# A change to a kernel

A Trainium2 kernel in Tile. Each change is traced through the code before it is run; then its result is given, and at the end why.

## The inputs

From the reference program:

~~~python
D_MODEL = 1024
BATCH = 1
SEQ = 256
DEPTH = 1
HEAD_DIM = 64
N_ATTN_HEADS = (D_MODEL // 2) // HEAD_DIM
ATTN_WIDTH = N_ATTN_HEADS * HEAD_DIM
MOBA_BLOCK = 256
MOBA_TOPK = 3
Q_CHUNK = 128
SGU_WIDTH = D_MODEL // 2
N_SGU_GROUPS = 8
SGU_GROUP_DIM = SGU_WIDTH // N_SGU_GROUPS
SGU_CHUNK = 128
D_FF = 4 * D_MODEL
N_MOD = 6
IN_WIDTH = 3 * ATTN_WIDTH + 2 * SGU_WIDTH + 2 * D_MODEL
EPS = 1e-6
_first_inputs = first_inputs
_narrow_inputs = first_inputs
DEPTH_2 = 2
GRID_W = 64
CTX_LEN = 256
MLA_HEADS = 8
Q_LORA = 256
KV_LORA = 128
QK_NOPE = 64
QK_ROPE = 32
V_HEAD = 64
QK_HEAD = QK_NOPE + QK_ROPE
ROPE_BASE = 10000.0
Q_BLOCK = 128
FNET_GROUPS = 4
FNET_GROUP_DIM = 64
FNET_C = FNET_GROUPS * FNET_GROUP_DIM
CONV_C = 256
CONV_W = 31
N_BRANCH = 3
PEER_HEADS = 8
N_KEYS = 128
N_EXPERTS = N_KEYS * N_KEYS
D_KEY = 128
PEER_TOPK = 16
PEER_CHUNK = 128
KV_IN = KV_LORA + QK_ROPE
REST_SPLITS = [Q_LORA, Q_LORA + FNET_C, Q_LORA + FNET_C + 2 * CONV_C]
def setup_inputs(seed=0):
    out = dict(first_inputs(seed))
    for name, value in second_inputs(seed + 1).items():
        if name != "x":
            out[name + "_2"] = value
    return out
def setup_inputs(seed=0):
    import zlib
    import numpy as np
    out = dict(_drawn_inputs(seed))
    spreads = {}
    factors = {'ctx_2': 8.0,
     'c_ctx_2': 8.0,
     'b_mod_2': 8.0,
     'g_norm1_2': 8.0,
     'g_ckv_2': 8.0,
     'w_ukv_2': 4.322,
     'g_cq_2': 8.0,
     'w_uq_2': 8.0,
     'g_qn_2': 8.0,
     'g_kn_2': 8.0,
     'b_dw_2': 8.0,
     'g_cln_2': 8.0,
     'b_cln_2': 8.0,
     'wb_attn_2': 4.219,
     'g_norm2_2': 8.0,
     'w_query_2': 3.843,
     'sub_keys_2': 3.848,
     'u_tab_2': 4.317,
     'v_tab_2': 3.868}
    for name, (base, spread) in spreads.items():
        noise = np.random.default_rng([zlib.crc32(name.encode()), seed]).standard_normal(out[name].shape)
        drawn = base * np.exp(spread * noise) if base else spread * noise
        out[name] = jnp.asarray(drawn.astype(out[name].dtype))
    for name, factor in factors.items():
        out[name] = (out[name] * factor).astype(out[name].dtype)
    return out
~~~

## The kernel

This version passes the check below. Parts that the changes do not touch are left out, as marked.

~~~python
import copy
from contextlib import contextmanager
import numpy as np
import concourse.bass as bass
import concourse.tile as tile
from concourse import mybir
F32 = mybir.dt.float32
FR = mybir.dt.float32r
BF = mybir.dt.bfloat16
HF = mybir.dt.float16
I32 = mybir.dt.int32
U32 = mybir.dt.uint32
AF = mybir.ActivationFunctionType
OP = mybir.AluOpType
AX = mybir.AxisListType
PSUM = bass.MemoryType.PSUM
D = 1024
T = 256
EPS = 1e-6
NEG = -1.0e30
NPICK = 128
# ... lines 22 to 37 stand in the diff
    return v.T
def _chunks(w, nk, cw):
    K, N = w.shape
    a = w.reshape(K // (128 * nk), nk, 128, N // cw, cw).transpose(3, 0, 2, 1, 4)
    return np.ascontiguousarray(a.reshape(N // cw, K // (128 * nk), 128, nk * cw))
def _dft():
    s = np.arange(256)
    ang = 2.0 * np.pi * ((s[:, None] * s[None, :]) % 256) / 256.0
    ct = np.cos(ang) / 16.0
    st = -np.sin(ang) / 16.0
    d = np.arange(64)
    a2 = 2.0 * np.pi * ((d[:, None] * d[None, :]) % 64) / 64.0
    bd = np.zeros((128, 256))
    for b in range(2):
        bd[b * 64:b * 64 + 64, b * 64:b * 64 + 64] = np.cos(a2) / 8.0
        bd[b * 64:b * 64 + 64, 128 + b * 64:128 + b * 64 + 64] = np.sin(a2) / 8.0
    tt = np.stack([ct, st], 1).reshape(2, 128, 2, 256).transpose(1, 0, 2, 3).reshape(128, 1024)
    return np.concatenate([bd, tt], 1)
def _rope():
    t = np.arange(256)
    row, col = t // 64, t % 64
    inv = (np.float32(10000.0) ** (-np.arange(0, 16, 2, dtype=np.float32) / np.float32(16))).astype(np.float32)
    ar = row[:, None].astype(np.float32) * inv
    ac = col[:, None].astype(np.float32) * inv
    ang = np.concatenate([ar, ar, ac, ac], 1).astype(np.float64)
    cos, sin = np.cos(ang), np.sin(ang)
# ... lines 64 to 77 left out
def _layout(inp):
    f = {k: np.asarray(v) for k, v in inp.items()}
    a = {"cst": _consts()}
    a["xT"] = np.ascontiguousarray(f["x"][0].T.reshape(8, 128, T).transpose(1, 0, 2).reshape(128, -1))
# ... lines 82 to 93 left out
    add("b_ada", _cols(f["b_ada"][0]))
# ... lines 95 to 127 left out
    for l in range(2):
# ... lines 129 to 132 left out
        a["w_in" + s] = _chunks(w, 4, 256)
        a["w_ukv" + s] = _chunks(f["w_ukv_2"][l], 1, 512)
        a["w_uq" + s] = _chunks(f["w_uq_2"][l], 2, 384)
        a["wb_attn" + s] = _chunks(f["wb_attn_2"][l], 4, 256)
        a["wb_fc" + s] = np.ascontiguousarray(np.concatenate(
            [_chunks(f["wb_fnet_2"][l], 2, 256), _chunks(f["wb_conv_2"][l], 2, 256)], 3))
        a["w_out" + s] = _chunks(f["w_out_2"][l], 4, 256)
        a["w_query" + s] = _chunks(f["w_query_2"][l], 4, 256)
        sk = f["sub_keys_2"][l]
        k = np.zeros((128, 8, 256), np.float32)
        for p in range(2):
            k[p * 64:p * 64 + 64, :, p * 128:p * 128 + 128] = sk[:, p].transpose(2, 0, 1)
        a["keys" + s] = np.ascontiguousarray(k.reshape(128, 2, 1024).transpose(1, 0, 2))
        u = f["u_tab_2"][l]
        if l in GATHER:
            a["u" + s] = u
        a["uT" + s] = np.ascontiguousarray(
            u.reshape(128, 128, 8, 128).transpose(0, 3, 2, 1).reshape(128, 128, 1024))
        a["v" + s] = f["v_tab_2"][l]
    return a
class Net:
    def __init__(self, nc, tc, A, wp, cst, pp):
        self.nc, self.tc, self.A = nc, tc, A
        self.wp, self.cp, self.pp, self.sb = wp, cst, pp, None
        self.side = "left"
        self.roles = {"ps": (pp, "ps", 2), "pt": (pp, "pg", 1), "po": (pp, "ps", 2), "mods": (pp, "gacc", 1)}
# ... lines 159 to 201 stand in the diff
    def weave(self, a, b):
        wait, rate = self.weaving
        credit = 0.0
        for n, step in enumerate(a):
            yield step
            if n + 1 >= wait and b is not None and self.ready():
                credit += rate
                while credit >= 1.0 and b is not None:
                    credit -= 1.0
                    got = next(b, "end")
                    if got == "end":
                        b = None
                    else:
                        yield got
# ... lines 216 to 222 stand in the diff
            self.after(ins, self.mark)
    def after(self, ins, earlier):
        self.tc.add_manual_dep(ins.ins, earlier.name, mybir.DependencyInfo(
            mybir.DependencyClass.Sync, mybir.DependencyReason.DATA), reason="pace")
    def tile(self, shape, dt=F32, tag=None, bufs=1):
        return self.sb.tile(shape, dt, name=tag, tag=tag, bufs=bufs)
    @contextmanager
    def scope(self, name):
        old = self.sb
        with self.tc.tile_pool(name=name, bufs=1, side=self.side, reuse_waits="tile") as p:
            self.sb = p
            yield p
        self.sb = old
    @contextmanager
    def psum(self, name):
        with self.tc.tile_pool(name=name, bufs=1, space=PSUM, reuse_waits="tile") as p:
            yield p
    def ps(self, shape=(128, 512), role="ps"):
        p, tag, n = self.roles.get(role, self.roles["ps"])
        return p.tile(list(shape), F32, name=tag, tag=tag, bufs=n)
    def mt(self):
        return self.tile([128, 512], F32, tag="mt", bufs=self.mts)
    def col(self, name, i=0, n=1, rows=128):
        p, w = COLS[name]
        return self.cols[:rows, p + i:p + i + n]
    def setup(self):
        nc, A = self.nc, self.A
        self.cols = self.cp.tile([128, A["cols"].shape[1]], F32, name="cols")
        self.cst = self.cp.tile([128, C_N], F32, name="cst")
        nrow = A["rows"].shape[0]
        self.rows = self.cp.tile([128, nrow], F32, name="rows")
        self.xT = self.cp.tile([128, 8, T], F32, name="xT")
# ... lines 255 to 258 left out
        nc.scalar.dma_start(self.xT.rearrange("p a b -> p (a b)"), A["xT"])
        r = A["rows"]
        nc.scalar.dma_start(self.rows, bass.AP(tensor=r.tensor, offset=r.offset, ap=[[0, 128], [1, nrow]]))
# ... lines 262 to 270 left out
        self.eye32 = self.cp.tile([128, 32, 32], BF, name="eye32")
        nc.vector.tensor_tensor(self.eye32, self.bc(io[:, :32], 1, [128, 32, 32]),
                                self.bc(io[:, :32], 2, [128, 32, 32]), op=OP.is_equal)
    @staticmethod
    def bc(ap, axis, shape):
        v = ap.rearrange("p (o a) -> p o a", o=1) if axis == 1 else ap.rearrange("p (a o) -> p a o", o=1)
        return v.to_broadcast(shape)
    def wload(self, ap, n=1024):
        t = self.wp.tile([128, 1024], F32, name="w", tag="w", bufs=WB[0])
        self.nc.sync.dma_start(t[:, :n], ap)
        return t
    def wload_a(self, ap, n):
        if not self.ahead:
            return self.wload(ap, n)
        t = self.tile([128, 768], F32, tag="wa", bufs=2)
        self.nc.sync.dma_start(t[:, :n], ap)
        return t
    def wsplit(self, ap, n=1024, lo_eng=None):
        nc = self.nc
        w = self.wload(ap, n)
        hi = self.wp.tile([128, 1024], FR, name="wh", tag="wh", bufs=WB[1])
        lo = self.wp.tile([128, 1024], FR, name="wl", tag="wl", bufs=WB[2])
        self.step = nc.scalar.activation(hi[:, :n], w[:, :n], AF.Copy)
        self.turn += 1
        eng = lo_eng or (nc.gpsimd if self.low[self.turn % len(self.low)] == "P" else nc.vector)
        bg = self.ahead_mods
# ... lines 297 to 303 stand in the diff
        mm = self.nc.tensor.matmul
        mm(out, a[0], b[0], start=start, stop=False, skip_group_check=True)
        mm(out, a[0], b[1], start=False, stop=False, skip_group_check=True)
        mm(out, a[1], b[0], start=False, stop=stop, skip_group_check=True)
    def mm_feat(self, ps, ap, src, k0, nk, first, last, off=0, n=1024):
        hl = ap if isinstance(ap, tuple) else self.wsplit(ap, n)
        hv, lv = [z[:, off:off + nk * 256].rearrange("p (k c) -> p k c", k=nk) for z in hl]
        for j in range(2):
            s = slice(j * 128, j * 128 + 128)
            for k in range(nk):
                self.mm3(ps[:, j * 256:j * 256 + 256], (hv[:, k, s], lv[:, k, s]),
                         (src[0][:, k0 + k, :], src[1][:, k0 + k, :]), first and j == 0 and k == 0,
                         last and j == 1 and k == nk - 1)
    def proj_feat(self, w, src, nk):
        ps = self.ps()
        nb = w.shape[0]
        for b in range(nb):
            self.mm_feat(ps, w[b], src, b * nk, nk, b == 0, b == nb - 1)
            yield self.step
        return ps
    def proj_tok(self, w, hT):
        ps = self.ps()
        for b in range(2):
            hi, lo = self.wsplit(w[b])
            hv, lv = [z.rearrange("p (k c) -> p k c", k=4) for z in (hi, lo)]
            for tt in range(2):
# ... lines 330 to 333 left out
            yield self.step
        return ps
    def mods_start(self, name, cname, M):
# ... lines 337 to 339 left out
        nc.scalar.activation(ca[:, :, 0:M], self.col(cname, 0, 8 * M).rearrange("p (k m) -> p k m", m=M), AF.Silu)
    def mods(self, w, bias, ca, M, g):
        nc = self.nc
        out = self.cp.tile([128, M, 16], F32, name=f"mod_{bias}{g}")
        bp = COLS[bias][0]
        ps = self.ps(role="mods")
        for k in range(8):
            t = [self.wload(w[k, :, 2 * g + h, :]) for h in range(2)]
            for h in (1, 0):
                for i in range(2):
                    j = 2 * h + i
                    mul = nc.tensor.matmul(ps[32 * j:32 * j + 32, :], ca[:, k, :], t[h][:, i * 512:i * 512 + 512],
                                           start=(k == 0), stop=(k == 7), skip_group_check=True,
                                           tile_position=(0, 32 * j))
            yield None
        r = self.wp.tile([128, 1024], F32, name="w", tag="w", bufs=WB[0])[:, 0:512]
        nc.scalar.activation(r, ps, AF.Copy)
        p2 = self.ps(role="mods")
        for b in range(4):
            nc.tensor.transpose(p2[:, b * 128:b * 128 + 128], r[:, b * 128:b * 128 + 128], self.ident)
        pv = p2.rearrange("p (b j m) -> p j b m", b=4, j=4)
        bv = self.cols[:, bp + g * 16:bp + g * 16 + 16].rearrange("p (j b) -> p j b", j=4)
        for m in range(M):
            nc.vector.tensor_tensor(out[:, m, :].rearrange("p (j b) -> p j b", j=4), pv[:, :, :, m], bv, op=OP.add)
        self.M[bias, g] = out
    def vectors(self):
        for l, g in ((0, 0), ("a", 0), (0, 1), (0, 2), ("a", 1), ("a", 2), (1, 0), (1, 1), (1, 2)):
            if l == "a":
                yield from self.mods(self.A["w_ada"], "b_ada", self.ca["c"], 1, g)
            else:
                yield from self.mods(self.A[f"w_mod{l}"], f"b_mod{l}", self.ca["c2"], 2, g)
    def mod(self, l, g, m):
        key = ("b_ada" if l == "a" else f"b_mod{l}", g)
        while key not in self.M:
            yield next(self.ahead_mods["steps"])
        v = self.M[key][:, m, :]
        return v[:, 0:8], v[:, 8:16]
    def gs(self, scale, g):
        t = self.cp.tile([128, 8], F32, name="gs" + g)
        self.nc.vector.scalar_tensor_tensor(t, scale, 1.0, self.col(g, 0, 8), op0=OP.add, op1=OP.mult)
        return t
    def rsqrt(self, r, v, t):
        nc = self.nc
        nc.vector.tensor_scalar(r.bitcast(I32), v.bitcast(I32), -0.5, 1597463007.0, op0=OP.mult, op1=OP.add)
        for _ in range(3):
            nc.vector.tensor_tensor(t, r, r, op=OP.mult)
            nc.vector.scalar_tensor_tensor(t, t, -0.5, v, op0=OP.mult, op1=OP.mult)
            nc.vector.scalar_tensor_tensor(r, t, 1.5, r, op0=OP.add, op1=OP.mult)
    def rstd_b(self, x, nk, n):
        nc = self.nc
        ps = self.ps()
        for i in range(nk // 2):
            sq = self.mt().rearrange("p (a b) -> p a b", a=2)
            nc.scalar.activation(sq, x[:, 2 * i:2 * i + 2, :], AF.Square)
            for tt in range(2):
                for j in range(2):
                    nc.tensor.matmul(ps[:, tt:tt + 1], sq[:, j, tt * 128:tt * 128 + 128], self.ones[n][:, 0:1],
                                     start=(i + j + tt == 0), stop=(2 * i + j + tt == nk), skip_group_check=True)
        w = self.tile([128, 4, 2], F32, tag="rstd", bufs=2)
# ... lines 399 to 406 left out
    def split_tile(self, tag, nk, bufs=1):
# ... lines 408 to 425 left out
    def resid(self, x, ps, f, gate, xin=None):
        old = x[:, 2 * f:2 * f + 2, :]
        if xin is not None:
# ... lines 429 to 431 left out
        for j in range(2):
            k = 2 * f + j
            self.nc.vector.scalar_tensor_tensor(x[:, k, :], ps[:, j * 256:j * 256 + 256], gate[:, k:k + 1],
# ... lines 435 to 443 left out
    def block1(self):
        with self.scope("b1m"):
            yield from self.block1_mix(self.xT)
    def block1_mix(self, x):
        nc, A = self.nc, self.A
        shift, scale = yield from self.mod("a", 0, 0)
        hT = self.norm_mod(x, self.gs(scale, "g_mix"), shift)
        W = A["w_in"]
# ... lines 452 to 466 left out
        for c in range(4):
            pg = yield from self.proj_feat(W[14 + c], hT, 4)
            sg = self.mt()
            nc.scalar.activation(sg, pg, AF.Sigmoid)
# ... lines 471 to 480 left out
        gate = (yield from self.mod("a", 1, 0))[0]
# ... lines 482 to 489 left out
        for c in range(4):
            self.resid(x, (yield from self.proj_feat(A["w_out"][c], m, 4)), c, gate, A["xT"])
    def block1_ffn(self):
        with self.scope("b1f"), self.psum("acc") as pool:
            yield from self._block1_ffn(self.xT, pool)
    def _block1_ffn(self, x, pool):
        nc, A = self.nc, self.A
        shift = (yield from self.mod("a", 1, 0))[1]
        scale, gate = yield from self.mod("a", 2, 0)
        hT = self.norm_mod(x, self.gs(scale, "g_ffn"), shift)
        acc = pool.tile([128, 8, T], F32, name="acc")
        ps = yield from self.proj_feat(A["w_ff1"][0], hT, 4)
        for i in range(16):
# ... lines 503 to 509 left out
            for j in range(2):
# ... lines 511 to 515 left out
                yield self.step
        self.add_acc(x, acc, gate)
# ... lines 518 to 535 left out
    def attn1(self, qk, v, oT):
# ... lines 537 to 550 left out
        for h in range(8):
# ... lines 552 to 560 left out
            vc, r = slice(h * 64, h * 64 + 64), slice(h % 2 * 64, h % 2 * 64 + 64)
            nc.tensor.matmul(po[r, :], v[:, 0, vc], pT[:, 0:256], start=True, stop=False, skip_group_check=True)
            nc.tensor.matmul(po[r, 128:256], v[:, 1, vc], pT[:, 256:384], start=False, stop=True,
# ... lines 564 to 576 left out
    def sgu(self, u, vs, yT):
# ... lines 578 to 585 left out
        for e in range(2):
            nc.scalar.dma_start(bs[e * 64:e * 64 + 64], bass.AP(
                tensor=b.tensor, offset=b.offset + e * 128, ap=[[0, 64], [256, 4], [1, 128]]))
        gr = self.flat(sg[:, 6:8, :])
        g = A["g_sgu"]
        nc.scalar.dma_start(gr, bass.AP(tensor=g.tensor, offset=g.offset, ap=[[0, 128], [1, 512]]))
# ... lines 592 to 636 left out
    def head_rstd(self, ps, w, ws, st, extra):
# ... lines 638 to 641 left out
        if extra is not None:
            nc.vector.tensor_scalar(st, st, extra, None, op0=OP.add)
        self.rstd_of(st, 96)
    def latent(self, l, kps, qps):
# ... lines 646 to 648 left out
        for tt in range(2):
# ... lines 650 to 652 left out
            if qps is not None:
# ... lines 654 to 657 left out
        if qps is not None:
# ... lines 659 to 662 left out
        cT = self.tile([128, 3 if qps is not None else 1, T], F32, tag="cnT")
        for f in range(3 if qps is not None else 1):
# ... lines 665 to 670 left out
    def four_keys(self, l, lat, rope, hh, kT, v):
# ... lines 672 to 675 left out
        for tt in range(2):
            yield None
            k96 = self.tile([128, 4, 96], F32, tag="k96", bufs=self.dbl)
# ... lines 679 to 694 left out
    def four_queries(self, l, lat, rope, hh, qT):
# ... lines 696 to 699 left out
        for tt in range(2):
            yield None
            q96 = self.tile([128, 4, 96], F32, tag="k96", bufs=self.dbl)
# ... lines 703 to 716 left out
    def heads_T(self, src, dst, t0, g):
# ... lines 718 to 720 left out
        self.nc.vector.tensor_scalar(dst[0:96, :, t0:t0 + 128], pt[0:96].rearrange("p (h t) -> p h t", h=4), g,
                                     None, op0=OP.mult)
    def attend(self, qT, keys, oT, hh):
        nc = self.nc
        nk = 2 * len(keys)
        for p2 in range(2):
            hp = 2 * hh + p2
            po_t = self.ps((128, T), "po")
            for e in range(2):
# ... lines 730 to 732 left out
                for qt in range(2):
                    ps = self.ps((128, nk * 128), "sc")
                    for i, (kT, _) in enumerate(keys):
# ... lines 736 to 745 left out
                for b in range(nk):
                    nc.tensor.matmul(po_t[r, :], keys[b // 2][1][:, b % 2, h, :], pT[:, b, :], start=(b == 0),
# ... lines 748 to 751 left out
    def fourier(self, zf, fT):
# ... lines 753 to 755 left out
        ab = [self.mt().rearrange("p (a b) -> p a b", a=2) for _ in range(2)]
# ... lines 757 to 762 left out
        ps = self.ps()
# ... lines 764 to 795 left out
    def keys_only(self, l, x, m, kc, vc):
        with self.scope("keys"):
            shift, scale = yield from self.mod(l, 0, m)
# ... lines 799 to 803 left out
            for hh in range(2):
                yield from self.four_keys(l, lat, None, hh, kc[:, 4 * hh:4 * hh + 4, :], vc[:, :, 4 * hh:4 * hh + 4, :])
    def mixer(self, l, x, m, given, own, xin=None):
        with self.scope("mix"):
            yield from self._mixer(l, x, m, given, own, xin)
    def _mixer(self, l, x, m, given, own, xin):
        nc, A, s = self.nc, self.A, str(l)
        shift, scale = yield from self.mod(l, 0, m)
        hT = self.norm_mod(x, self.gs(scale, "g_norm1" + s), shift)
        W = A["w_in" + s]
# ... lines 814 to 833 left out
        m32 = x if xin is not None else self.tile([128, 8, T], F32, tag="m32")
        oT = self.split_tile("o", 4)
        def attention():
            kc, vc = given()
            for hh in range(2):
                hs = slice(4 * hh, 4 * hh + 4)
                qT = self.tile([128, 4, T], F32, tag="q4", bufs=self.hbufs)
                if own:
                    kx = self.tile([128, 4, T], F32, tag="k4", bufs=self.hbufs)
                    vx = self.tile([128, 2, 4, 64], F32, tag="v4", bufs=self.hbufs)
                    keys = [(kc[:, hs, :], vc[:, :, hs, :]), (kx, vx)]
                else:
                    keys = [(kc[:, hs, :], vc[:, :, hs, :])]
                yield from self.four_keys(l, lat, rope, hh, *keys[-1])
                yield from self.four_queries(l, lat, rope, hh, qT)
                yield from self.attend(qT, keys, oT, hh)
        def branches():
            for c in range(4):
                self.act_pair(sig, c, (yield from self.proj_feat(W[5 + c], hT, 4)), AF.Sigmoid)
            for g in range(2):
# ... lines 854 to 858 left out
                for c in range(4):
# ... lines 860 to 869 left out
                    yield self.step
        yield from self.weave(branches(), attention())
        gate = (yield from self.mod(l, 1, m))[0]
# ... lines 873 to 880 left out
        for c in range(4):
            self.resid(x, (yield from self.proj_feat(A["w_out" + s][c], mT, 4)), c, gate, xin)
# ... lines 883 to 890 left out
    def route(self, l, hT, outs):
# ... lines 892 to 895 left out
        keys = []
        for i in range(2):
            t = self.tile([128, 1024], F32, tag="keys", bufs=2)
            nc.sync.dma_start(t, A["keys" + s][i])
            keys.append(t.rearrange("p (h n) -> p h n", h=4))
        cand = self.tile([128, 8, NCAND], F32, tag="cand")
        nc.vector.memset(cand, -3.0e38)
        for tt in range(2):
            v16 = self.tile([128, 8, 2, 16], F32, tag="v16")
            i16 = self.tile([128, 8, 2, 16], U32, tag="i16")
            for hp in range(4):
                yield None
                ps = self.ps()
                for e in range(2):
                    h = 2 * hp + e
                    nc.tensor.matmul(ps[:, e * 256:e * 256 + 256], q[:, h, tt * 128:tt * 128 + 128],
                                     keys[h // 4][:, h % 4, :], start=True, stop=True, skip_group_check=True)
# ... lines 913 to 947 left out
            i12, gate = outs[tt]
# ... lines 949 to 958 left out
            nc.vector.tensor_tensor(gate, best, best[:, :, 0:1].to_broadcast([128, 8, 16]), op=OP.subtract)
            nc.scalar.activation(gate, gate, AF.Exp)
            nc.vector.tensor_reduce(gst[:, 0, :], gate, axis=AX.X, op=OP.add)
            nc.vector.reciprocal(gst[:, 1, :], gst[:, 0, :])
            nc.vector.tensor_tensor(gate, gate, self.bc(gst[:, 1, :], 2, [128, 8, 16]), op=OP.mult)
    def routes(self, keep):
        return [(self.tile([128, 2, 128], F32, tag="i12", bufs=2),
                 keep.tile([128, 8, 16], F32, name="gate", tag="gate", bufs=2)) for _ in range(2)]
    def gather_route(self, l, x, m):
        nc, A, s = self.nc, self.A, str(l)
        keep = self.sb
        eidi = [self.tile([128, 128], I32, tag="eidi", bufs=2) for _ in range(2)]
        eidT = [self.tile([128, 128], I32, tag="eidT", bufs=2) for _ in range(2)]
        ht = [self.tile([128, 1024], F32, tag="htok", bufs=2) for _ in range(2)]
        with self.scope("route"):
            routes = self.routes(keep)
            shift = (yield from self.mod(l, 1, m))[1]
            scale = (yield from self.mod(l, 2, m))[0]
            hT = self.norm_mod(x, self.gs(scale, "g_norm2" + s), shift)
            for tt in range(2):
                for f in range(2):
                    ps = self.ps()
                    for k in range(4):
                        for i in range(2):
                            nc.tensor.matmul(ps[:, k * 128:k * 128 + 128],
# ... lines 984 to 990 stand in the diff
                eid = self.tile([128, 128], F32, tag="eid")
                nc.vector.scalar_tensor_tensor(eid, i12[:, 0, :], 128.0, i12[:, 1, :], op0=OP.mult, op1=OP.add)
                nc.vector.tensor_copy(eidi[tt], eid)
                pe = self.ps((128, 128))
                self.transpose_into(pe, eid)
                nc.vector.tensor_copy(eidT[tt], pe)
        return [(eidi[tt], eidT[tt], ht[tt], routes[tt][1].rearrange("p h k -> p (h k)")) for tt in range(2)]
    def fetch(self, tab, idx):
        t = self.tile([128, 1024], F32, tag="ug", bufs=4)
        f = self.nc.gpsimd.indirect_dma_start(
            out=t, out_offset=None, in_=tab, in_offset=bass.IndirectOffsetOnAxis(ap=idx, axis=0))
        self.behind(f)
        return t, f.ins
    def gather(self, s, x, gcol, picks):
        nc, A = self.nc, self.A
        for tt in range(2):
            eidi, eidT, ht, gate = picks[tt]
            sc = self.tile([128, 128], F32, tag="sdot")
            for k in range(128):
                ut, _ = self.fetch(A["u" + s], eidi[:, k:k + 1])
                j = self.tile([128, 512], F32, tag="gz", bufs=2).bitcast(BF)
                nc.vector.scalar_tensor_tensor(j, ut, 1.0, ht, op0=OP.mult, op1=OP.mult,
                                               accum_out=sc[:, k:k + 1])
                yield None
            act = self.tile([128, 128], F32, tag="act")
            nc.scalar.activation(act, sc, AF.Gelu_apprx_tanh)
            nc.vector.tensor_tensor(act, act, gate, op=OP.mult)
            if VSUM[tt]:
                for k in range(128):
                    vt, _ = self.fetch(A["v" + s], eidi[:, k:k + 1])
# ... lines 1021 to 1040 left out
            for q in range(2):
                ga = self.ps()
                for b in range(4):
                    Z = self.tile([128, 2, 8, 32], F32, tag="gz", bufs=2)
                    for e in range(2):
                        t0 = q * 64 + e * 32 + b * 8
                        nc.vector.tensor_tensor(Z[:, e], self.eye32[:, b * 8:b * 8 + 8, :],
                                                self.bc(actT[:, t0:t0 + 8], 2, [128, 8, 32]), op=OP.mult)
# ... lines 1049 to 1059 left out
                                                       vt[e][0][:, n * 512:n * 512 + 512], start=(mm == 0),
                                                       stop=(mm == 31), skip_group_check=True, tile_position=(0, c))
                                if e == 0:
                                    self.after(mul, vt[1][1])
                        yield None
                g = self.tile([128, 512], F32, tag="gz", bufs=2)
                nc.scalar.activation(g, ga, AF.Copy)
                ps = self.ps()
                for c in range(4):
                    self.transpose_into(ps[:, c * 128:c * 128 + 128], g[:, c * 128:c * 128 + 128])
                for c in range(4):
                    for n in range(2):
                        k = 4 * n + c
                        xs = x[:, k, tt * 128 + q * 64:tt * 128 + q * 64 + 64]
                        nc.vector.scalar_tensor_tensor(xs, ps[:, c * 128 + n * 64:c * 128 + n * 64 + 64],
                                                       gcol[:, k:k + 1], xs, op0=OP.mult, op1=OP.add)
    def peer_dense(self, l, x, m, ahead, units):
        nc, A, s = self.nc, self.A, str(l)
        with self.scope("peerd"):
            iT = self.tile([128, 2, T], HF, tag="iT")
            gp = self.tile([128, 2, T], HF, tag="gp")
            hT = self.split_tile("h", 8)
            shift = (yield from self.mod(l, 1, m))[1]
            scale, gcol = yield from self.mod(l, 2, m)
            with self.scope("early") as early:
                pre = [early.tile([128, 16, T], F32, name="G", tag="G", bufs=units[0]) for _ in range(ahead)]
# ... lines 1086 to 1092 stand in the diff
                        ts = slice(tt * 128, tt * 128 + 128)
                        i12, gate = routes[tt]
                        pt = self.ps((128, 384))
                        for p in range(2):
                            self.transpose_into(pt[:, p * 128:p * 128 + 128], i12[:, p, :])
                        self.transpose_into(pt[:, 256:384], gate.rearrange("p h k -> p (h k)"))
                        for p in range(2):
                            nc.vector.tensor_copy(iT[:, p, ts], pt[:, p * 128:p * 128 + 128])
                        nc.vector.tensor_scalar(gT[:, ts], pt[:, 256:384], GSCALE, None, op0=OP.mult)
                        nc.vector.tensor_copy(gp[:, 0, ts], gT[:, ts])
                        nc.vector.tensor_tensor(gp[:, 1, ts], gT[:, ts], gp[:, 0, ts], op=OP.subtract)
                with self.scope("dense") as late:
                    yield from self.dense(s, hT, iT, gp, pre, (early, late), units, x, gcol)
    def dense(self, s, hT, iT, gp, pre, pools, units, x, gcol):
        nc, A = self.nc, self.A
        NI, TB, TG, NP = 32, 8, 16, 64
        iota = self.tile([128, 128, TB], HF, tag="iotaT")
        nc.vector.tensor_copy(iota, self.bc(self.cst[:, C_IOTA:C_IOTA + 128], 2, [128, 128, TB]))
        free = [[8 * (j + 1) for j in range(len(pre))] + [0] * (units[0] - len(pre)), [0] * units[1]]
        home, start = [], []
        for u in range(8):
            w = 1 if u < 2 or not free[0] or min(free[1]) < min(free[0]) else 0
            at = free[w].index(min(free[w]))
            home.append(w)
            if u % 2 == 0:
                start.append(max(0, 8 * u - 16))
            start[-1] = max(start[-1], free[w][at])
            free[w][at] = 8 * (u + 1)
        G = []
        def gate_rows(q, t0, n):
            if t0 == 0:
                for u in range(2 * q, 2 * q + 2):
                    G.append(pools[home[u]].tile([128, 16, T], F32, name="G", tag="G", bufs=units[home[u]]))
            isl = slice(q * NI, q * NI + NI)
            for u in range(t0, t0 + n, TG):
                ps = self.ps(role="pt")
                for v in range(u, u + TG, TB):
                    ohB = self.tile([128, 128, TB], HF, tag="ohB", bufs=2)
                    ohA = self.tile([128, NI, TB], HF, tag="ohA", bufs=2)
                    A2 = self.tile([128, 2, NI, TB], HF, tag="A2", bufs=2)
                    ts = slice(v, v + TB)
                    nc.vector.tensor_tensor(ohB, iota, self.bc(iT[:, 1, ts], 1, [128, 128, TB]), op=OP.is_equal)
                    nc.vector.tensor_tensor(ohA, iota[:, isl], self.bc(iT[:, 0, ts], 1, [128, NI, TB]),
                                            op=OP.is_equal)
                    for i in range(2):
                        nc.vector.tensor_tensor(A2[:, i], ohA, self.bc(gp[:, i, ts], 1, [128, NI, TB]), op=OP.mult)
                    for j in range(TB):
                        o = (v - u + j) * NI
                        for i in range(2):
                            nc.tensor.matmul(ps[:, o:o + NI], ohB[:, :, j], A2[:, i, :, j], start=(i == 0),
                                             stop=(i == 1), skip_group_check=True)
                pv = ps.rearrange("p (t h i) -> p h i t", h=2, i=16)
                for h in range(2):
                    nc.scalar.activation(G[2 * q + h][:, :, u:u + TG], pv[:, h], AF.Copy, scale=1.0 / GSCALE)
        def scores(j, a, role):
            ps = self.ps(role=role)
            for e in range(2):
                hi, lo = self.wsplit(A["uT" + s][2 * j + e])
                for k in range(8):
                    ks = slice(k * 128, k * 128 + 128)
                    self.mm3(ps[:, e * 256:e * 256 + 256], (hi[:, ks], lo[:, ks]), (hT[0][:, k, :], hT[1][:, k, :]),
                             e == 0 and k == 0, e == 1 and k == 7)
                yield self.step
            nc.scalar.activation(a, ps, AF.Gelu_apprx_tanh)
        def weights(j, a):
            i = 2 * j
            nc.vector.tensor_tensor(a, a, self.flat(G[i // 16][:, i % 16:i % 16 + 2, :]), op=OP.mult)
            wh = self.tile([128, 512], FR, tag="dh", bufs=2)
            wl = self.tile([128, 512], FR, tag="dl", bufs=2)
            self.split_from(wh, wl, a)
            return wh, wl
        def outputs(j, wh, wl):
            for e in range(2):
                i = 2 * j + e
                hi, lo = self.wsplit(A["v" + s][i * 128:i * 128 + 128, :], lo_eng=nc.gpsimd)
                es = slice(e * 256, e * 256 + 256)
                for d in range(8):
                    ds = slice(d * 128, d * 128 + 128)
# ... lines 1171 to 1187 stand in the diff
                yield from scores(j, made[j], "ps")
        with self.psum("acc") as pool:
            acc = pool.tile([128, 8, T], F32, name="acc")
            yield from score_of(0)
            for j in range(NP):
                w = weights(j, made[j])
                yield from score_of(j + 1)
                yield from outputs(j, *w)
                for q in range(1, 4):
                    n = 16 * q - start[q]
                    if start[q] <= j < 16 * q:
                        gate_rows(q, (j - start[q]) * (T // n), T // n)
            self.add_acc(x, acc, gcol)
    def dump(self, name, t):
# ... lines 1202 to 1284 stand in the diff
    def store(self):
        nc, A = self.nc, self.A
        for tt in range(2):
            o = self.tile([128, 1024], F32, tag="out", bufs=2)
            for f in range(2):
                ps = self.ps()
                for k in range(4):
                    self.transpose_into(ps[:, k * 128:k * 128 + 128],
                                        self.xT[:, 4 * f + k, tt * 128:tt * 128 + 128])
                nc.scalar.activation(o[:, f * 512:f * 512 + 512], ps, AF.Copy)
            nc.sync.dma_start(A["out"][tt * 128:tt * 128 + 128, :], o)
def build(nc, tc, A):
    with tc.tile_pool(name="cst", bufs=1) as cst, tc.tile_pool(name="wp", bufs=1) as wp, \
            tc.tile_pool(name="pp", bufs=1, space=PSUM) as pp:
        Net(nc, tc, A, wp, cst, pp).run()
def kernel(**inputs):
    import concourse.bacc as _bacc
    import concourse.tile as _tile
    from concourse.bass_utils import run_bass_kernel_spmd as _run
    a = _layout(inputs)
    nc = _bacc.Bacc("TRN2", target_bir_lowering=False, num_devices=1)
    arrays, A = {}, {}
    for name, arr in a.items():
        arrays[f"in_{name}_dram"] = arr
        A[name] = nc.dram_tensor(f"in_{name}_dram", arr.shape, mybir.dt.from_np(arr.dtype),
                                 kind="ExternalInput").ap()
    A["out"] = nc.dram_tensor("out_0_dram", (T, D), F32, kind="ExternalOutput").ap()
# ... lines 1312 to 1315 left out
~~~

## The check

Each version is built for the chip and then run in the instruction-level simulator with its race detector on. The run must end, and the outputs must be finite and agree with the reference within bounds. A version can fail by a data race, a semaphore race, a deadlock, NaN or inf, wrong values, a read of memory that it has not written, or a refusal by the build. The simulator fills memory that was never written with NaN and refuses most reads of bytes that still belong to an earlier tile. Tile gives a tile its slot at its first write; tiles of one tag take their slots in the order in which the code first writes them, while other ready work may be reordered; a deadlock over slots is found when the kernel is built. The race detector takes semaphore waits and drains, with what follows from them, as order. Queue order serves between TensorE's matmuls and transposes, except in the row-tile case below; on another engine it does not order a compute instruction's write after an earlier compute instruction's read, whatever the distance. It also counts as data races, when nothing orders them, two engines on one PSUM bank and 32-partition quadrant, reads included; two matmuls from different row tiles of one tiling mode into one bank and quadrant; and two Pool instructions in which different Q7 cores both read or both write the same 16 partitions, the cores being counted from each operand's start partition. A wait on an engine's compute instruction covers its earlier compute instructions. Most reads of SBUF or PSUM bytes last written under another tensor's name are refused, padding included.

## Change 1, to the kernel above

~~~diff
--- before.py
+++ after.py
@@ -22,16 +22,17 @@
 NCAND = 112
 GSCALE = 2.0 ** 15
 GATHER = (0,)
-PACE = ((1, 1, 1), (1, 2, 1.4), (1, 1, 1.0), (1, 1.3, 1.0), (1, 1, 0.8))
-LOW = (("P", "V"), "VP", "V", "V", "VP", "V")
+PACE = {"b1": (1.3, 1.3), "ffn": (1.8, 1.8), "mix0": (0.75, 0.75), "route0": (1.0, 1.0), "gate0": (1.0, 1.0),
+        "pre0": (1.0, 1.0), "out0": (1.0, 1.0), "mix1": (1.36, 1.36)}
+LOW = {"cmix": "V", "croute": "P", "keys": "V", "b1": "V", "b1r": "P", "ffn": "VP", "mix0": "VP", "route0": "VP",
+       "gate0": "P", "pre0": "P", "out0": "VP", "mix1": "V", "route1": "V", "gate1": "P", "pre1": "P", "out1": "V"}
 MIX = ((1, 2, 1, 1), (0, 4, 1, 2))
-MODS = (0.4, 0.1, 0.3)
+MODS = (0.53, 0.13, 0.51)
 WB = (4, 3, 2)
 WEAVE = ((99, 1.0), (0, 99.0), (99, 1.0))
-VSUM = (0, 1)
-RANK = (0, 0, 0)
-SHARE = ((0.3, 1.0), (0.5, 1.2))
-MTS = (3, 2)
+VSUM = (0, 0)
+SHARE = ((0.3, 1.32), (0.8, 2))
+MTS = (3, 2, 4)
 DENSE = ((2, (2, 2, 1)), (4, (4, 2, 1)))
 def _cols(v):
     v = np.asarray(v).reshape(-1, 128)
@@ -159,43 +160,37 @@
         self.step, self.mark, self.mts = None, None, 4
         self.M, self.ca, self.cpqs = {}, {}, 1
         self.steps, self.past, self.dbl = None, set(), 2
-        self.rank, self.credit = 0, 0.0
+        self.phase = None
         self.low, self.turn, self.ahead, self.hbufs = "V", 0, 0, 1
         self.weaving, self.ready = WEAVE[0], lambda: True
     def view(self, side):
         v = copy.copy(self)
         v.side = side
         return v
-    def ranked(self, steps):
-        if not self.rank:
-            return next(steps, "end")
-        with self.tc.high_priority(offset=self.rank):
-            return next(steps, "end")
+    def enter(self, phase):
+        self.phase, self.low = phase, LOW[phase]
     def advance(self):
-        got = self.ranked(self.steps)
+        got = next(self.steps, "end")
         if isinstance(got, str):
             self.past.add(got)
         return got
-    def between(self, work, side, word):
+    def between(self, work, side, word, share):
+        credit = 0.0
         while word not in side.past:
-            got = side.advance()
-            self.credit += SHARE[len(side.past) % 2][got is None]
-            while self.credit >= 1.0:
-                self.credit -= 1.0
-                if self.ranked(work) == "end":
+            credit += share[side.advance() is None]
+            while credit >= 1.0:
+                credit -= 1.0
+                if next(work, "end") == "end":
                     return
     def until(self, word):
         while word not in self.past:
             self.advance()
-    def alongside(self, lead, side, rate):
+    def alongside(self, lead, side):
         credit = 0.0
-        while True:
-            step = self.ranked(lead)
-            if step == "end":
-                return
+        for step in lead:
             if step is not None:
                 side.mark = step.ins
-            credit += rate[min(len(side.past), len(rate) - 1)]
+            credit += PACE[self.phase][step is None]
             while credit >= 1.0:
                 credit -= 1.0
                 side.advance()
@@ -216,7 +211,7 @@
         if b is not None:
             yield from b
     def alone(self, lead):
-        while self.ranked(lead) != "end":
+        for _ in lead:
             pass
     def behind(self, ins):
         if self.mark is not None:
@@ -297,7 +292,8 @@
         bg["credit"] += bg["rate"]
         while bg["credit"] >= 1.0:
             bg["credit"] -= 1.0
-            next(bg["steps"], None)
+            if bg["last"] not in self.M:
+                next(bg["steps"], None)
         eng.tensor_tensor(lo[:, :n], w[:, :n], hi[:, :n].bitcast(F32), op=OP.subtract)
         return hi, lo
     def mm3(self, out, a, b, start, stop):
@@ -984,7 +980,6 @@
                                              hT[i][:, 4 * f + k, tt * 128:tt * 128 + 128].bitcast(F32),
                                              self.ident, start=(i == 0), stop=(i == 1), skip_group_check=True)
                     nc.scalar.activation(ht[tt][:, f * 512:f * 512 + 512], ps, AF.Copy)
-            self.rank = RANK[0]
             yield from self.route(l, hT, routes)
             for tt in range(2):
                 i12 = routes[tt][0]
@@ -1086,7 +1081,6 @@
                 with self.scope("route") as rp:
                     self.norm_mod(x, self.gs(scale, "g_norm2" + s), shift, hT)
                     routes = self.routes(rp)
-                    self.rank = RANK[1]
                     yield from self.route(l, hT, routes)
                     gT = self.tile([128, T], F32, tag="gT")
                     for tt in range(2):
@@ -1171,17 +1165,18 @@
                     self.mm3(acc[:, d, :], (hi[:, ds], lo[:, ds]), (wh[:, es], wl[:, es]),
                              i == 0 and d % 2 == 0, i == 127 and d % 2 == 1)
                 yield self.step
-        gate_rows(0, 0, T)
-        yield None
-        self.rank = 0
+        self.enter("gate" + s)
+        for t0 in range(0, T, 64):
+            gate_rows(0, t0, 64)
+            yield None
         made = {}
-        low, self.low = self.low, "P"
+        self.enter("pre" + s)
         with self.psum("pre") as pool:
             self.roles["pre"] = (pool, "pre", 2)
             for j in range(8 * len(pre)):
                 made[j] = self.flat(pre[j // 8])[:, j % 8 * 512:j % 8 * 512 + 512]
                 yield from scores(j, made[j], "pre")
-        self.low = low
+        self.enter("out" + s)
         def score_of(j):
             if j < NP and j not in made:
                 made[j] = self.tile([128, 512], F32, tag="da", bufs=units[2])
@@ -1202,83 +1197,89 @@
         if "dbg_" + name in self.A:
             self.nc.sync.dma_start(self.A["dbg_" + name], t.rearrange("p a b -> p (a b)"))
     def context(self, pool, kc, vc):
-        self.rank = RANK[2]
         self.roles = {"ps": (pool, "psc", 2), "pt": (pool, "ptc", 1), "po": (pool, "poc", 1)}
+        self.enter("cmix")
         yield from self.mixer(0, self.cT, 1, lambda: (kc, vc), False, self.A["cT"])
         yield "mixed"
         self.dump("c1", self.cT)
+        self.roles = {"ps": (self.pp, "gacc", 1)}
         with self.scope("peer"):
+            self.enter("croute")
             picks = yield from self.gather_route(0, self.cT, 1)
             yield "routed"
-            self.roles = {"ps": (self.pp, "gacc", 1)}
-            self.rank = 0
             gcol = (yield from self.mod(0, 2, 1))[1]
             with self.scope("gather"):
                 yield from self.gather("0", self.cT, gcol, picks)
         self.dump("c2", self.cT)
+        self.enter("keys")
         with self.scope("kv1") as p:
             self.vc1 = p.tile([128, 2, 8, 64], F32, name="vc1")
             yield from self.keys_only(1, self.cT, 1, self.cT, self.vc1)
             yield "keys"
+    def first(self):
+        yield from self.block1()
+        self.mts = 4
+        yield from self.mod("a", 2, 0)
+        self.roles["mods"] = (self.pp, "pg", 1)
+        self.enter("ffn")
+        self.ahead_mods["rate"], self.ahead_mods["last"] = MODS[1], None
+        yield from self.block1_ffn()
     def run(self):
         self.setup()
         self.mods_start("2", "c2", 2)
         self.mods_start("1", "c", 1)
-        self.ahead_mods = {"steps": self.vectors(), "credit": 0.0, "rate": 0.0}
+        self.ahead_mods = {"steps": self.vectors(), "credit": 0.0, "rate": 0.0, "last": ("b_ada", 2)}
         c = self.view("right")
-        c.mts, c.dbl = 3, 1
-        main = dict(self.roles)
+        c.dbl = 1
+        self.enter("b1")
         with self.scope("kv0") as kp:
             kc, vc = kp.tile([128, 8, T], F32, name="kc0"), kp.tile([128, 2, 8, 64], F32, name="vc0")
+            work = self.first()
             with self.psum("pc") as pool:
                 c.steps = c.context(pool, kc, vc)
                 self.alone(c.mod(0, 0, 1))
                 self.ahead_mods["rate"] = MODS[0]
-                self.low, c.low = LOW[0]
-                self.mts, c.mts = MTS
-                work = self.block1()
-                self.between(work, c, "routed")
-                self.alongside(work, c, PACE[0])
-                c.until("routed")
-            self.low, self.mts = LOW[1], 4
-            self.alone(self.mod("a", 2, 0))
-            self.roles["mods"] = main["mods"] = (self.pp, "pg", 1)
-            self.ahead_mods["rate"] = MODS[1]
-            work = self.block1_ffn()
-            self.between(work, c, "routed")
-            self.alongside(work, c, PACE[1])
+                self.mts, c.mts = MTS[:2]
+                self.between(work, c, "mixed", SHARE[0])
+                self.alone(self.mod("a", 2, 0))
+                self.ahead_mods["rate"] = 0.0
+            self.low = LOW["b1r"]
+            c.mts = MTS[2]
+            self.between(work, c, "routed", SHARE[1])
+            self.alongside(work, c)
             self.alone(self.mod(1, 0, 0))
             self.ahead_mods["rate"] = 0.0
             self.dump("x0", self.xT)
             with self.psum("pa") as pool:
+                main = dict(self.roles)
                 self.roles.update(sc=(pool, "sc", 2), pt=(pool, "ptx", 1), po=(pool, "po", 1))
                 self.ahead, self.mts, self.hbufs, self.dbl = MIX[0]
                 self.weaving = WEAVE[1]
-                self.low = LOW[2]
-                self.alongside(self.mixer(0, self.xT, 0, lambda: (kc, vc), True), c, PACE[2])
+                self.enter("mix0")
+                self.alongside(self.mixer(0, self.xT, 0, lambda: (kc, vc), True), c)
             self.dump("x1", self.xT)
-        self.low = LOW[3]
         self.mts, self.dbl = 4, 2
         self.roles = main
-        self.alongside(self.peer_dense(0, self.xT, 0, *DENSE[0]), c, PACE[3])
+        self.enter("route0")
+        self.alongside(self.peer_dense(0, self.xT, 0, *DENSE[0]), c)
         self.dump("x2", self.xT)
         self.roles = dict(main)
         with self.psum("pa") as pool:
             self.roles.update(sc=(pool, "sc", 2), pt=(pool, "ptx", 1), po=(pool, "po", 1))
             self.ahead, self.mts, self.hbufs, self.dbl = MIX[1]
             self.weaving, self.ready = WEAVE[2], lambda: "keys" in c.past
-            self.low = LOW[4]
+            self.enter("mix1")
             self.ahead_mods["rate"] = MODS[2]
             def given():
                 c.until("keys")
                 return self.cT, c.vc1
-            self.alongside(self.mixer(1, self.xT, 0, given, True), c, PACE[4])
+            self.alongside(self.mixer(1, self.xT, 0, given, True), c)
         self.dump("x3", self.xT)
         self.alone(self.mod(1, 2, 0))
         self.ahead_mods["rate"] = 0.0
         c.until("end")
         self.roles = main
-        self.low = LOW[5]
+        self.enter("route1")
         self.alone(self.peer_dense(1, self.xT, 0, *DENSE[1]))
         with self.scope("out"):
             self.store()
~~~

### Trace

1. The hunks, in order.
- Constants: `PACE` and `LOW` become dicts keyed by phase; `MODS` rates change; `VSUM` becomes `(0, 0)`; `RANK` goes; `SHARE` changes; `MTS` gains a third value, 4 (tag `mt`).
- `Net`: `ranked` goes, `enter` comes, `between` takes `share`, `alongside` reads `PACE[self.phase]`.
- `alone`: plain loop.
- `wsplit`: background mods steps stop once `bg["last"]` is in `self.M` (tags `w`, `gacc`, `pg`).
- `gather_route`, `peer_dense`: `self.rank` lines go.
- `dense`: `gate_rows(0, ...)` in four calls of 64 with yields (tags `G`, `pg`); `low` set through `enter`.
- `context`: the switch to `{"ps": (self.pp, "gacc", 1)}` moves ahead of `gather_route`.
- `first` and `run`: pool `pc` closes at "mixed"; `block1` and `block1_ffn` form one generator; `main` is copied later.

2. Are all dictionary keys present? `alongside` runs on the main view. The first call starts in "b1" or "ffn". Then come "mix0", then "route0", "gate0", "pre0", "out0", then "mix1". All eight are in `PACE`. Layer 1's dense runs under `alone`, which needs only `LOW`, and "route1", "gate1", "pre1", "out1" are there, as are "cmix", "croute", "keys". Each value is a pair indexed by a bool, which is valid.

3. Which PSUM tag do the mods use? `vectors` order: (0,0), (a,0), (0,1), (0,2), (a,1), (a,2), (1,0), (1,1), (1,2). `vectors()` is bound to the main view, whose `roles["mods"]` is `(pp, "gacc", 1)` until `first` sets `(self.pp, "pg", 1)`. Does a mods group hold the single `gacc` slot while the context allocates from it? Before `pc` closes, `self.alone(self.mod("a", 2, 0))` steps until `("b_ada", 2)` is in `self.M`. `self.M[bias, g] = out` has no yield after it. The same `next` therefore runs on into group (1,0): `ps = self.ps(role="mods")`, two `wload`s, the k=0 matmuls, then `yield None`.

4. Following that step. At this point the role is still `gacc` unless `first` has already passed its role switch. The mods steps for (a,2): eight `next` calls write k=0..7. The ninth runs the copy, the transposes into `p2`, the add, sets `M["b_ada", 2]`, and enters `mods(w_mod1, "b_mod1", ..., 0)`. There it allocates a new tile with tag `gacc`, bufs 1, and issues four matmuls with `start=(k == 0)` into it. The tile's first write gives it the one slot. It is released only after k=1..7 and `nc.scalar.activation(r, ps, AF.Copy)`.

5. Could `first` have switched to `pg` earlier? In `first`, `yield from self.mod("a", 2, 0)` comes before the role switch, so the step that completes (a,2) always precedes the switch. Whether the step comes from `wsplit`, from `run` or from `first`, the `ps` tile of group (1,0) is tagged `gacc`. Only its `p2` and later groups can land on `pg`. The guard `if bg["last"] not in self.M` stops after this step, not before it.

6. What did the passing code do with the same tile? There, too, (1,0)'s `ps` could be on `gacc`, but the context switched to `gacc` only after "routed". With rate 0.4 and no guard, the mods ran on during `block1` and the routing, so group (1,0) had room to finish before the gather's first `ga = self.ps()`, which also came after 128 fetch steps. The new code sets `rate` to 0.0 and holds the group at k=0.

7. Who takes `gacc` next? After "mixed", `between(work, c, "routed", SHARE[1])` first calls `side.advance()`. The context sets `roles = {"ps": (self.pp, "gacc", 1)}` and enters `gather_route`. `mod(0,1,1)` and `mod(0,2,1)` are already in `M`, so they yield nothing. `norm_mod` is left out; the printed loop then runs `ps = self.ps()` four times with matmuls into each, with no yield. These tiles carry tag `gacc`. The first is first written after (1,0)'s `ps` in code order, so it waits for that tile's release. That release needs k=1..7, which are traced later: only once `first` sets `MODS[1]` and `last = None`, at 0.13 per `wsplit` (about 54 splits for seven steps, 62 with the copy), or at `self.alone(self.mod(1, 0, 0))`.

8. Can the later mods steps run ahead of the waiting context work? Other ready work may be reordered, so the question is whether k=1..7 depend on the blocked route. Each step does `self.wload`, tag `w`, bufs `WB[0]` = 4, first written in code order. Every `w` tile traced between must obtain a slot first. The route's query projection (lines 892 to 895) is left out. The printed `w_query` layout of `_chunks(..., 4, 256)` fits `proj_feat`, and the new "croute": "P" entry is read only by `wsplit`. In `wsplit`, `w` is freed after `hi` (tag `wh`, bufs 3) and `lo` (tag `wl`, bufs 2) are written. Those slots are freed by the matmuls of `mm_feat`, which write `ps = self.ps()`, a `gacc` tile for the context. With four chunks of two blocks, the context makes eight splits. Splits 1 and 2 fill both `wl` slots; their matmuls wait on `gacc`. The next `lo` has no slot, so its `w` stays held, and the four `w` slots fill. The k=1 `wload` of the mods comes later in tag order and gets no slot. The cycle: `gacc` waits on mods k=7, which waits on `w`, which waits on `wl`, which waits on `gacc`.

9. Does `block1` finishing early break the cycle? If the "ffn" phase had begun before "mixed", the group could have completed. The "b1r" entry is set after `pc` closes, which points to `block1` still running then, and with share (0.3, 1.32) the work advances 0.3 per context split step. Even in "ffn", about 60 splits are needed, while the context's first `gacc` write comes on the first advance and its splits follow at once, one per 0.8 work step. The exact step counts lie in omitted lines.

10. Remaining places. `gate_rows(0, t0, 64)`: t0=0 appends both `G` tiles, and t0=64, 128, 192 cover u up to 255 in steps of 16, so all 256 columns are written. `VSUM = (0, 0)` sends tt=1 through the matmul path, whose indices `tt * 128 + q * 64` stay under 256. `main` is copied after `first` has ended and before `roles.update`, so it holds `pg` for mods. PSUM in "ffn": `ps` 2 banks, `pg` 1, `gacc` 1, `acc` 8192 bytes = 4, total 8. `c.mts` = 4 applies in new scopes; the SBUF total cannot be formed, and the nesting of `b1f` inside `kv0` on the left side depends on pool rules that the Trainium skill does not say.

11. Weighing. The open `gacc` tile of group (1,0) follows from printed lines on every schedule (steps 3 to 5), and the context now asks for the same single slot straight away. Closing the cycle rests on the context's splits through the shared `w`, `wh`, `wl` tags, partly in omitted lines. A space refusal is possible but not shown. The forecast is a deadlock over slots, found at build.

Verdict before the run: it deadlocks (chance of passing: 14 in 100).

### Result

The version deadlocked.

~~~text
DeadlockException: Deadlock detected!
Tile gsg_norm20_11037 (needed by I-11038, InstTensorScalarPtr from kernel.py::375) is waiting for a slot of tag 'gsg_norm20' (without tag= or offset=, a tile's tag is its name) of pool 'cst' (bufs=1); all of that tag's slots are held by gsg_norm20_4387.
Tile wh_4647 (needed by I-4649, InstActivation from kernel.py::288) is waiting for a slot of tag 'wh' (without tag= or offset=, a tile's tag is its name) of pool 'wp' (bufs=3); all of that tag's slots are held by wh_4500, wh_4530, wh_4591.
Tile gacc_4389 (needed by I-4392, InstMatmult from kernel.py::392) is waiting for a slot of tag 'gacc' (without tag= or offset=, a tile's tag is its name) of pool 'pp' (bufs=1); all of that tag's slots are held by gacc_3234.
Tile wl_4592 (needed by I-4594, InstTensorTensor from kernel.py::297) is waiting for a slot of tag 'wl' (without tag= or offset=, a tile's tag is its name) of pool 'wp' (bufs=2); all of that tag's slots are held by wl_4501, wl_4531.
Tile w_4794 (needed by I-4795, InstDMACopy from kernel.py::275) is waiting for a slot of tag 'w' (without tag= or offset=, a tile's tag is its name) of pool 'wp' (bufs=4); all of that tag's slots are held by w_4589, w_4645, w_4706, w_4762.
If the tiles on a line above must be live at the same time, raise bufs= for their tag or give some of them another tag.
  line 1313, in kernel: with _tile.TileContext(nc, schedule_with_timeline_sim=True) as tc:
~~~

## Trying a fix

Steps 4 to 8 found this: `gacc_3234` is group (1,0)'s paused tile, and `gacc_4389` is `rstd_b`'s. The `wl`, `wh` and `w` lines are step 8's queue. The repair tried here is to pause between groups. `alone(self.mod(1, 0, 0))` can likewise strand (1,1) on `pg` before `gate_rows`.

~~~diff
--- before.py
+++ after.py
@@ -359,4 +359,5 @@
             nc.vector.tensor_tensor(out[:, m, :].rearrange("p (j b) -> p j b", j=4), pv[:, :, :, m], bv, op=OP.add)
         self.M[bias, g] = out
+        yield None
     def vectors(self):
         for l, g in ((0, 0), ("a", 0), (0, 1), (0, 2), ("a", 1), ("a", 2), (1, 0), (1, 1), (1, 2)):
@@ -1223,5 +1224,5 @@
         self.roles["mods"] = (self.pp, "pg", 1)
         self.enter("ffn")
-        self.ahead_mods["rate"], self.ahead_mods["last"] = MODS[1], None
+        self.ahead_mods["rate"], self.ahead_mods["last"] = MODS[1], ("b_mod1", 0)
         yield from self.block1_ffn()
     def run(self):
@@ -1270,5 +1271,5 @@
             self.weaving, self.ready = WEAVE[2], lambda: "keys" in c.past
             self.enter("mix1")
-            self.ahead_mods["rate"] = MODS[2]
+            self.ahead_mods["rate"], self.ahead_mods["last"] = MODS[2], ("b_mod1", 2)
             def given():
                 c.until("keys")
~~~

Each group now ends in its own yield, so the guard stops after (a,2) with `gacc` free, and after (1,0) with `pg` free for the gates of layer 0. Groups (1,1) and (1,2) run in the mixer of layer 1, where `pt` is `ptx`. Each group takes one more step, which shifts the interleaving. Omitted routing lines might hold two context PSUM tiles at once on the single `gacc` slot. That is the main remaining risk, and a pass is more likely than not. Chance of passing: 69 in 100.

The patched version passed the check.

The run confirms that pausing between groups cures the fault for the check; it was not run on a chip. The two `last` edits were not tested alone. They also bar groups (1,1) and (1,2) from starting in "ffn", so that possible overlap is given up. Whether the counts there reach (1,1) without them depends on left-out lines. The message does not say whose tile `gacc_3234` is, but the printed code leaves one candidate. The tile `gsg_norm20_4387` just before `gacc_4389` marks the start of the context's `norm_mod`, its first use of `gacc`, and every group up to (a,2) is complete by then.

## Why change 1 failed

The rule is the check's: tiles of one tag are first written in code order, and the message shows a first write waiting for a held slot. The kernel before the change had the same run-on between groups, but its context took PSUM from pool `pc` until "routed", and the mods kept stepping with no guard to hold a group open.

On a chip. The build stops while the instructions are being ordered, so no program exists and nothing reaches a chip.

The trace in hindsight. Steps 3 to 5 decided it with the open tile of group (1,0), and step 8 closed the cycle through `wl` and `w`; the message adds `wh`. Step 7 followed the printed `ps = self.ps()` loop and set the left-out `norm_mod` aside, while the first waiter is the `ps` of `rstd_b`, an earlier tile of the same tag. Step 8's eight splits rested on left-out lines and the `w_query` layout, and step 9's claim that `block1` was still running was a guess. Step 10's doubts on SBUF space and on the nesting of `b1f` are settled: the patched version builds and passes.

To carry over. When a background generator is stopped on a "done" flag, follow the last `next` to its actual yield and list the tiles it has already first written. If one holds the only slot of a tag that another stream now takes, check that its remaining steps do not queue behind that stream in a shared tag.
